# A change to a kernel

A Trainium2 kernel in raw Bass. Each change is traced through the code before it is run; then its result is given, and at the end why.

## The inputs

From the reference program:

~~~python
D_MODEL = 1024
BATCH = 1
SEQ = 1024
DEPTH = 1
HEAD_DIM = 64
N_HEADS_DIL = D_MODEL // (2 * HEAD_DIM)
N_HEADS_NA = D_MODEL // (2 * HEAD_DIM)
WIDTH_DIL = N_HEADS_DIL * HEAD_DIM
WIDTH_NA = N_HEADS_NA * HEAD_DIM
MIX_WIDTH = WIDTH_DIL + WIDTH_NA
DIL_PATTERNS = ((128, 1), (512, 4), (2048, 16))
DIL_BLOCK = 64
GRID_W = 64
NA_WIN_ROWS = 8
NA_WIN_COLS = 16
NA_Q_ROWS = 4
NA_Q_COLS = 16
NA_K_COLS = 32
N_GROUPS = 4
EXPERTS_PER_GROUP = 4
N_EXPERTS = N_GROUPS * EXPERTS_PER_GROUP
TOP_K_EXPERT = 2
D_EXPERT = 256
RMS_EPS = 1e-6
NEG_INF = -1e30
D_MIX = D_MODEL
EPS = 1e-6
GLA_HEADS = 4
GLA_DV_TOTAL = D_MIX // 2
GLA_DK_TOTAL = GLA_DV_TOTAL // 2
GLA_DK = GLA_DK_TOTAL // GLA_HEADS
GLA_DV = GLA_DV_TOTAL // GLA_HEADS
GLA_LOW_RANK = 16
GLA_GATE_NORM = 16.0
GLA_CHUNK = 64
S5_WIDTH = D_MIX // 4
S5_GROUP = 16
S5_GROUPS = S5_WIDTH // S5_GROUP
S5_STATE = 64
S5_DT_MIN = 1e-3
S5_DT_MAX = 1e-1
RG_WIDTH = D_MIX // 4
RG_HEADS = 4
RG_HEAD_DIM = RG_WIDTH // RG_HEADS
def setup_inputs(seed=0):
    out = dict(first_inputs(seed))
    for name, value in second_inputs(seed + 1).items():
        if name != "x":
            out[name + "_2"] = value
    return out
def setup_inputs(seed=0):
    import zlib
    import numpy as np
    out = dict(_drawn_inputs(seed))
    spreads = {}
    factors = {'b_group': 5.342,
     'b_router': 3.451,
     's5_lambda_re_2': 200.0,
     's5_lambda_im_2': 34.92,
     's5_log_dt_2': 30.344,
     's5_c_re_2': 21.416,
     's5_b_re_2': 8.0,
     's5_b_im_2': 8.0,
     's5_c_im_2': 8.0}
    for name, (base, spread) in spreads.items():
        noise = np.random.default_rng([zlib.crc32(name.encode()), seed]).standard_normal(out[name].shape)
        drawn = base * np.exp(spread * noise) if base else spread * noise
        out[name] = __import__('jax').numpy.asarray(drawn.astype(out[name].dtype))
    for name, factor in factors.items():
        out[name] = (out[name] * factor).astype(out[name].dtype)
    return out
~~~

## The kernel

This version passes the check below. Parts that the changes do not touch are left out, as marked.

~~~python
import concourse.bass as bass
from concourse import mybir
from contextlib import ExitStack
import numpy as np
P = 128
S = 1024
D = 1024
NT = D // P
HALF = 512
DH = 64
NH = 16
NEG = -1e30
EPS = 1e-6
SLOTS = 4
RING = 4
STRIP = 1920
NF, NI = 7 * P, 5 * P
N_EXP, N_GRP, EPG = 16, 4, 4
F_EXP = 256
NBLK = 2 * S // P + N_EXP - 1
# ... lines 21 to 26 stand in the diff
_at = 0
for _name, _n in (("norm_mix", 8), ("g_out", 8), ("norm_ffn", 8), ("norm_final", 8), ("attn_norm", 8),
                  ("gk_bias", 2), ("gla_norm", 1), ("lam_re", 8), ("lam_im", 8), ("log_dt", 8), ("s5_d", 2),
                  ("b_glu", 2), ("s5_norm", 2), ("rg_w", 8), ("rg_cb", 2), ("rg_ba", 2), ("rg_bx", 2),
                  ("rg_lam", 2), ("rg_norm", 2), ("mlp_norm", 8), ("ff_w", 3 * FF), ("ff_cb", FF), ("final_norm", 8)):
# ... lines 32 to 43 left out
def build(nc, xT, params, w_in, w_out, w_moe, w_in2, w_out2, w_up, w_down, dil_strip, na_strip, s5_b, s5_c, out):
    f32, i32, u32 = mybir.dt.float32, mybir.dt.int32, mybir.dt.uint32
    ALU, ACT, AX = mybir.AluOpType, mybir.ActivationFunctionType, mybir.AxisListType
    x_slots = nc.dram_tensor("x_slots", (NBLK * P, D), f32, kind="Internal").ap()
    y_slots = nc.dram_tensor("y_slots", (NBLK * P, D), f32, kind="Internal").ap()
    ctx = ExitStack()
    with ctx:
        def sb(name, shape, dt=f32):
# ... lines 52 to 60 stand in the diff
        s5p = sb("s5p", [P, 26, 8])
        sp4 = sb("sp4", [P, 2])
        epsc = sb("epsc", [P, 1])
        negm = sb("negm", [P, 4])
        den = sb("den", [P, 4])
# ... lines 66 to 71 stand in the diff
            return cst[:, MCOLS[name] + c:MCOLS[name] + c + n]
        ones, ident = mat("ones"), mat("ident")
        mix_ones = ones
        w_loaded = [sem(f"w_loaded{i}") for i in range(RING)]
        mm_done = sem("mm_done")
        x_loaded = [sem(f"x_loaded{i}") for i in range(4)]
        cst_loaded = sem("cst_loaded")
        strip_loaded = [sem(f"strip_loaded{i}") for i in range(2)]
        x_again = sem("x_again")
        s5_loaded = sem("s5_loaded")
        zero_set, slots_zeroed, x_scattered = sem("zero_set"), sem("slots_zeroed"), sem("x_scattered")
        expert_dma = [sem(f"expert_dma{i}") for i in range(XBUF)]
        expert_loaded, blocks_done = sem("expert_loaded"), sem("blocks_done")
        block_loaded = [sem(f"block_loaded{i}") for i in range(2)]
        y_stored = [sem(f"y_stored{i}") for i in range(3)]
        y_gathered = [sem(f"y_gathered{i}") for i in range(4)]
        member_ready, rank_read, dispatch_ready, xtm_ready = (
            sem("member_ready"), sem("rank_read"), sem("dispatch_ready"), sem("xtm_ready"))
        xT_ready, up_ready, hT_ready, y_ready, ysum_ready = (
            sem("xT_ready"), sem("up_ready"), sem("hT_ready"), sem("y_ready"), sem("ysum_ready"))
        ysum_added = sem("ysum_added")
# ... lines 93 to 98 stand in the diff
        h_ready = sem("h_ready")
        gdiff_ready, gexp_done, tdiff_ready, texp_done = (
            sem("gdiff_ready"), sem("gexp_done"), sem("tdiff_ready"), sem("texp_done"))
        silu_ready = sem("silu_ready")
        in2_ready = sem("in2_ready")
        qz_ready, onep_ready, s5v_ready, pool_link, s5c_ready = (sem(n) for n in ("qz_ready", "onep_ready", "s5v_ready", "pool_link", "s5c_ready"))
        conv_ready, gates_ready, tanh_ready, root_ready, ggate_ready, rg_ready = (
            sem("conv_ready"), sem("gates_ready"), sem("tanh_ready"), sem("root_ready"), sem("ggate_ready"), sem("rg_ready"))
        s5b_ready, s5bT_ready, s5x_ready, s5y_ready, s5g_ready, s5s_ready, s5_ready = (
            sem("s5b_ready"), sem("s5bT_ready"), sem("s5x_ready"), sem("s5y_ready"), sem("s5g_ready"), sem("s5s_ready"), sem("s5_ready"))
        s5in_ready, gk_biased, gexps_used, decay_ready, gk_abs, gk_exp, gk_ln, bc_ready, gexps, gprods, klT_ready, state_ready, intra_ready, o_ready, gsilu, gla_ready = (
            sem(n) for n in ("s5in_ready", "gk_biased", "gexps_used", "decay_ready", "gk_abs", "gk_exp", "gk_ln", "bc_ready", "gexps", "gprods", "klT_ready", "state_ready",
                             "intra_ready", "o_ready", "gsilu", "gla_ready"))
        conv0_ready, conv1_ready, gelu_ready, ffact_ready = (
            sem("conv0_ready"), sem("conv1_ready"), sem("gelu_ready"), sem("ffact_ready"))
        dve_link, act_link = sem("dve_link"), sem("act_link")
# ... lines 115 to 125 stand in the diff
            return at[0] - k
        norms = []
        sq_base = [0]
# ... lines 129 to 144 stand in the diff
        use_s, use_t, use_o = {}, {}, {}
        for t in range(NU + LAG_O):
            if t < NU:
                use_s[t] = take(1)
            if 0 <= t - LAG_T < NU:
# ... lines 150 to 159 stand in the diff
        use_x, use_g, use_y, use_h = {}, {}, {}, {}
        for t in range(NBLK + 2):
            for lag, of in ((0, use_x), (1, use_g), (2, use_y), (1, use_h)):
                if 0 <= t - lag < NBLK:
                    of[t - lag] = take(1)
        P_YSUM = take(8)
# ... lines 166 to 186 left out
        P_KLT = take(2)
        P_KV = take(8)
        P_SC = take(4)
        P_O = []
        n_gla = []
        for h in range(4):
# ... lines 193 to 201 stand in the diff
        for u in range(NU):
            emptied[use_s[u]], emptied[use_t[u]], emptied[use_o[u]] = (scores_ready, u + 1), (pT_ready, u + 1), (heads_done, u + 1)
        emptied[P_ROUTE], emptied[P_RANK] = (gdiff_ready, 1), (rank_read, 1)
        for b in range(NBLK):
            emptied[use_x[b]], emptied[use_g[b]] = (xT_ready, b + 1), (up_ready, b + 1)
            emptied[use_h[b]], emptied[use_y[b]] = (hT_ready, b + 1), (y_ready, b + 1)
        for m in range(8):
            emptied[P_OUT + m] = (h_ready, m + 1)
# ... lines 210 to 216 stand in the diff
        for m in range(19):
            emptied[MAIN[m]] = (in2_ready, m + 1)
        for m in range(2):
            emptied[P_S5T + m] = (s5bT_ready, m + 1)
            emptied[P_GLU + m] = (s5s_ready, m + 1)
            emptied[P_GK + m] = (gk_biased, m + 1)
            emptied[P_KLT + m] = (klT_ready, m + 1)
        for m in range(4):
            emptied[P_RG[m]] = (gates_ready, m + 1)
# ... lines 226 to 236 stand in the diff
            return W[:, p0:p0 + 2, :]
        EC, ES, TA, TB = [Wp[19], Wp[21]], [Wp[20], Wp[22]], Wp[23], Wp[24]
# ... lines 239 to 245 stand in the diff
              "w2": (368, 8), "t4": (376, 32), "v4b": (408, 32), "c4": (440, 32), "tm": (472, 8), "gs": (480, 8),
              "t5": (488, 32), "nblk": (520, 16), "ends": (536, 16), "start": (552, 16), "fe": (568, NBLK), "fq": (600, NBLK),
              "s1": (640, 128), "s2": (768, 128), "member": (896, 128), "p1": (1024, 8), "p2": (1032, 8),
              "p1i": (1040, 8), "p2i": (1048, 8), "wait_i": (1056, NBLK), "page_i": (1088, NBLK), "ends_i": (1120, 16),
              "tot": (1152, 128), "base": (1280, 144), "cmp": (1424, 16 * NBLK), "ntok": (1936, 16)}
        routing = W[:, 8:10, :].rearrange("p a b -> p (a b)")
# ... lines 252 to 260 left out
        xw = W[:, 13:13 + XBUF * XPG, :].rearrange("p a b -> p (a b)")
        YG = [Wp[13 + i] for i in range(4)]
        @block.sync
        def _(sp):
            def experts():
                for e in range(N_EXP):
                    if e == 0:
                        sp.wait_ge(mm_done, done(use_o[NU - 1]))
                        sp.wait_ge(heads_done, NU)
                    if e == 2:
                        sp.wait_ge(mm_done, done(P_RANK - 1))
                    if e >= XBUF:
                        if e == XBUF:
                            sp.wait_ge(dispatch_ready, 1)
                        sp.wait_ge(blocks_done, sp.value_load(R("ends_i")[0:1, e - XBUF:e - XBUF + 1].bitcast(i32), min_val=1, max_val=NBLK + 1))
                    sp.dma_start(xw[:, (e % XBUF) * XPG * S:(e % XBUF + 1) * XPG * S], w_moe[e]).then_inc(expert_dma[e % XBUF], 16)
                    if e >= 1:
                        sp.wait_ge(expert_dma[(e - 1) % XBUF], 16 * ((e - 1) // XBUF + 1))
                        sp.sem_inc(expert_loaded, 1)
                sp.wait_ge(expert_dma[(N_EXP - 1) % XBUF], 16 * ((N_EXP - 1) // XBUF + 1))
                sp.sem_inc(expert_loaded, 1)
            for i in range(4):
                sp.dma_start(hT[:, 2 * i:2 * i + 2, :], xT[:, 2 * i:2 * i + 2, :]).then_inc(x_loaded[i], 16)
                if i == 0:
                    sp.dma_start(cst[:], params).then_inc(cst_loaded, 16)
            for u, src in enumerate(units):
# ... lines 287 to 298 stand in the diff
            sp.wait_ge(out_stored, 16 * NT)
        STRIPS = [hT[:, 0:2, :].rearrange("p a b -> p (a b)")[:, 0:STRIP],
                  hT[:, 2:4, :].rearrange("p a b -> p (a b)")[:, 0:STRIP]]
        SB = [hT[:, 4, :], hT[:, 5, :], W[:, 24, :]]
        PT = [hT[:, 6, :], hT[:, 7, :]]
# ... lines 304 to 329 stand in the diff
                for name in ("p1i", "p2i"):
                    pool.indirect_dma_start(x_slots, bass.IndirectOffsetOnAxis(ap=R(name)[:, tt:tt + 1].bitcast(u32), axis=0),
                                            Wp[tt], None, bounds_check=NBLK * P - 1, oob_is_err=True).then_inc(x_scattered, 16)
            pool.wait_ge(x_scattered, 16 * 2 * NT)
            for b in range(NBLK):
                if b >= 2:
                    pool.wait_ge(mm_done, done(use_x[b - 2]))
                pool.dma_start(XB[b % 2], x_slots[b * P:(b + 1) * P, :]).then_inc(block_loaded[b % 2], 16)
            for i in range(3):
                pool.wait_ge(y_stored[i], 16 * ((NBLK - i + 2) // 3))
            pool.wait_ge(mm_done, done(use_y[NBLK - 1]))
            for tt in range(NT):
                for r, name in enumerate(("p1i", "p2i")):
# ... lines 343 to 345 left out
                    pool.indirect_dma_start(YG[k], None, y_slots, bass.IndirectOffsetOnAxis(ap=R(name)[:, tt:tt + 1].bitcast(u32), axis=0),
                                            bounds_check=NBLK * P - 1, oob_is_err=True).then_inc(y_gathered[k], 16)
            pool.wait_ge(ysum_ready, NT)
            pool.dma_start(W[:, 10:12, :], s5_b).then_inc(s5_loaded, 16)
            pool.dma_start(Wp[18][:, 0:512], s5_c).then_inc(s5_loaded, 16)
            links = [0]
            def link(ins):
                links[0] += 1
                ins.then_inc(pool_link, 1)
                pool.wait_ge(pool_link, links[0])
            for j in range(8):
# ... lines 357 to 361 left out
                link(pool.tensor_tensor(QB, vr, es, ALU.mult))
                pool.tensor_tensor(vr, vr, ec, ALU.mult)
# ... lines 364 to 369 stand in the diff
                if n >= SLOTS:
                    pe.wait_ge(*emptied[n - SLOTS])
                return PS[n % SLOTS]
            def unit(u):
                pe.wait_ge(w_loaded[u % RING], 16 * (u // RING + 1))
                return ring[:, u % RING, :]
            def column_tile(u, n, rhs, kt=NT):
                ps, w = slot(n), unit(u)
                for half in range(2):
                    for k in range(kt):
                        mm = pe.matmul(ps[:, half * HALF:(half + 1) * HALF], w[:, k * P:(k + 1) * P],
# ... lines 381 to 386 stand in the diff
                    for k in range(NT):
                        mm = pe.matmul(ps[:, tt * P:(tt + 1) * P], lhs[k][:, tt * P:(tt + 1) * P],
                                       w[:, k * P:(k + 1) * P], start=(k == 0), stop=(k == NT - 1))
                mm.then_inc(mm_done, 1)
            def norm(c):
                ps = slot(c["use"])
                for t in range(c["tiles"]):
                    pe.wait_ge(sq_ready, c["sq0"] + t + 1)
                    for half in range(2):
                        mm = pe.matmul(ps[:, half * HALF:(half + 1) * HALF], ones,
                                       c["scratch"][t % 2][:, half * HALF:(half + 1) * HALF],
                                       start=(t == 0), stop=(t == c["tiles"] - 1))
# ... lines 399 to 415 stand in the diff
                                   k[:, c0:c1], start=True, stop=True)
                mm.then_inc(mm_done, 1)
# ... lines 418 to 433 left out
            pe.wait_ge(qkv_ready, 24)
            for t in range(NU + LAG_O):
                if t < NU:
                    scores(t)
                if 0 <= t - LAG_T < NU:
                    turn(t - LAG_T)
                if 0 <= t - LAG_O < NU:
# ... lines 441 to 449 stand in the diff
            for tt in range(NT):
                for k in range(NT):
                    mm = pe.matmul(ps[:, tt * 20:(tt + 1) * 20], Bp[k][:, tt * P:(tt + 1) * P],
# ... lines 453 to 462 left out
            pe.matmul(ps[:, HALF:HALF + P], ones, R("member"), start=True, stop=True).then_inc(mm_done, 1)
# ... lines 464 to 506 left out
            pe.wait_ge(normed, n_att2["index"] + 1)
# ... lines 508 to 607 left out
            for h in range(4):
# ... lines 609 to 612 left out
                for tt in range(NT):
                    o = ps[:, tt * P:(tt + 1) * P]
                    mm = pe.matmul(o, vv[:, tt, h * P:(h + 1) * P], Mp[h][:, tt * P:(tt + 1) * P], start=True, stop=False)
                    for c in range(2):
# ... lines 617 to 619 left out
                        mm = pe.matmul(ps[:, n * CH:(n + 1) * CH], states[m][r0:r0 + DH, n, :],
                                       Wp[PG_Q + m][r0:r0 + DH, n * CH:(n + 1) * CH], start=False, stop=(c == 1))
                mm.then_inc(mm_done, 1)
                norm(n_gla[h])
            pe.wait_ge(gla_ready, 4)
# ... lines 625 to 646 stand in the diff
            links = [0]
            def link(ins):
                links[0] += 1
                ins.then_inc(act_link, 1)
                act.wait_ge(act_link, links[0])
            def norm(c, gate=None):
                for t in range(c["tiles"]):
                    if gate is not None:
                        gate(t)
                    if c["sq0"] + t >= 2:
# ... lines 657 to 671 stand in the diff
                act.wait_ge(mm_done, done(n))
                ps = PS[n % SLOTS]
                if m < 16:
                    dst, src = Wp[m], ps[:, :]
                else:
                    dst = W[:, 16:24, (m - 16) * P:(m - 15) * P]
                    src = ps[:, :].rearrange("p (a b) -> p a b", a=NT)
                act.activation(dst, src, ACT.Copy, scale=DH ** -0.5 if m < 8 else 1.0).then_inc(qkv_ready, 1)
# ... lines 680 to 684 left out
                               accum_out=den[:, u % 4:u % 4 + 1]).then_inc(exp_done, 1)
            def copy_pT(u):
# ... lines 687 to 694 stand in the diff
            for t in range(NU + LAG_T):
                if t < NU:
                    expo(t)
                if t >= LAG_T:
                    copy_pT(t - LAG_T)
            def heads_gate(t):
# ... lines 701 to 706 stand in the diff
            act.wait_ge(gdiff_ready, 1)
            act.activation(R("gd"), R("gd"), ACT.Exp).then_inc(gexp_done, 1)
            act.wait_ge(tdiff_ready, 1)
            act.activation(R("d1"), R("d1"), ACT.Exp).then_inc(texp_done, 1)
            for tt in range(NT):
                act.wait_ge(mm_done, done(P_XTM + tt))
                act.activation(Wp[tt], PS[(P_XTM + tt) % SLOTS][:, :], ACT.Copy).then_inc(xtm_ready, 1)
            act.wait_ge(x_scattered, 16 * 2 * NT)
            def block_xT(b):
# ... lines 716 to 718 left out
                act.activation(XT[b % 2], PS[use_x[b] % SLOTS][:, :], ACT.Copy).then_inc(xT_ready, 1)
            def block_silu(b):
# ... lines 721 to 723 left out
                act.activation(SG[b % 2], PS[use_g[b] % SLOTS][:, 0:F_EXP], ACT.Silu).then_inc(silu_ready, 1)
# ... lines 725 to 734 left out
            def fin1_gate(t):
                act.wait_ge(normed, n_fin1["index"] + 1)
            norm(n_att2, fin1_gate)
            act.wait_ge(normed, n_att2["index"] + 1)
# ... lines 739 to 742 left out
            def take_out(count=1):
                for _ in range(count):
# ... lines 745 to 748 left out
                    if m < 14:
                        dst, src = dsts[m], ps[:, :]
                    elif m < 18:
                        dst, src = vdst[:, :, (m - 14) * P:(m - 13) * P], ps[:, :].rearrange("p (a b) -> p a b", a=NT)
                    else:
                        dst, src = Bp[0][0:16, :], ps[0:16, :]
                    act.activation(dst, src, ACT.Copy, scale=DH ** -0.5 if m in (6, 7) else 1.0).then_inc(in2_ready, 1)
            take_out(6)
            for c in range(2):
                act.wait_ge(mm_done, done(P_S5T + c))
                act.activation(BT[c], PS[(P_S5T + c) % SLOTS][:, :], ACT.Copy).then_inc(s5bT_ready, 1)
# ... lines 760 to 781 left out
            for c in range(2):
                n = P_GLU + c
                act.wait_ge(mm_done, done(n))
                act.activation(Wp[22 - c], PS[n % SLOTS][:, :], ACT.Sigmoid, bias=par("b_glu", c)).then_inc(s5s_ready, 1)
# ... lines 786 to 805 left out
            for m in range(2):
                n = P_KLT + m
                act.wait_ge(mm_done, done(n))
                act.activation(Wp[21 + m], PS[n % SLOTS][:, :], ACT.Copy).then_inc(klT_ready, 1)
            for h in range(4):
                act.activation(Wp[PG_G + h], Wp[PG_G + h], ACT.Silu).then_inc(gsilu, 1)
            for h in range(4):
# ... lines 813 to 816 left out
                act.activation(n_gla[h]["src"][0], PS[n % SLOTS][:, :], ACT.Copy).then_inc(o_ready, 1)
                act.wait_ge(o_ready, h + 1)
                norm(n_gla[h])
# ... lines 820 to 827 stand in the diff
                act.activation(Wp[22 + j % 3], PS[n % SLOTS][:, :], ACT.Identity, bias=par("ff_cb", j),
# ... lines 829 to 836 stand in the diff
            links = [0]
            def link(ins):
                links[0] += 1
                ins.then_inc(dve_link, 1)
                dve.wait_ge(dve_link, links[0])
            def norm(c, last=None):
                r = c["scratch"][2]
                dve.wait_ge(std_ready, c["index"] + 1)
# ... lines 845 to 850 stand in the diff
                        ins.then_inc(last, 1)
                if last is None:
# ... lines 853 to 859 stand in the diff
                return small[:, free.pop(0), :]
            def ts(out, a, s1, s2, op0, op1=ALU.bypass):
                if s2 is None:
# ... lines 863 to 867 left out
            def tt_(out, a, b, op, signal=None):
                ins = dve.tensor_tensor(out, a, b, op)
                if signal is None:
                    link(ins)
                else:
                    ins.then_inc(signal, 1)
# ... lines 874 to 1004 left out
            def head_out(u):
# ... lines 1006 to 1009 left out
                dve.tensor_copy(Bp[h // 2][r0:r0 + DH, i * P:(i + 1) * P], PS[n % SLOTS][0:DH, 0:P]).then_inc(heads_done, 1)
# ... lines 1011 to 1019 left out
            def add_to_h(n0, base):
                for m in range(8):
                    dve.wait_ge(mm_done, done(n0 + m))
                    dve.tensor_tensor(Hp[m], PS[(n0 + m) % SLOTS][:, :], Hp[m], ALU.add).then_inc(h_ready, 1)
# ... lines 1024 to 1036 left out
            dve.tensor_tensor(v3("gd", 4), g4, bc("gm", 4), ALU.subtract).then_inc(gdiff_ready, 1)
# ... lines 1038 to 1053 left out
            dve.tensor_tensor(R("d1"), R("m2"), R("m1"), ALU.subtract).then_inc(tdiff_ready, 1)
# ... lines 1055 to 1072 left out
            base = R("base")
# ... lines 1074 to 1104 left out
            dve.sem_inc(blocks_done, 1)
            dve.wait_ge(x_scattered, 16 * 2 * NT)
            def block_up(b):
# ... lines 1108 to 1110 left out
                dve.tensor_tensor(HA[b % 2], PS[use_g[b] % SLOTS][:, F_EXP:2 * F_EXP], SG[b % 2], ALU.mult).then_inc(up_ready, 1)
            def block_hT(b):
# ... lines 1113 to 1115 left out
                dve.tensor_copy(HAT[b % 2], PS[use_h[b] % SLOTS][:, 0:F_EXP]).then_inc(hT_ready, 1)
            def block_y(b):
                dve.wait_ge(mm_done, done(use_y[b]))
                dve.sem_inc(blocks_done, 1)
                if b >= 3:
                    dve.wait_ge(y_stored[b % 3], 16 * (b // 3))
                dve.tensor_copy(YB[b % 3], PS[use_y[b] % SLOTS][:, :]).then_inc(y_ready, 1)
# ... lines 1123 to 1126 left out
            for tt in range(NT):
# ... lines 1128 to 1135 left out
                cols = hT[:, :, tt * P:(tt + 1) * P]
# ... lines 1137 to 1142 left out
            for j in range(8):
                cols = slice(j * P, (j + 1) * P)
# ... lines 1145 to 1147 left out
            for j in range(8):
                cols = slice(j * P, (j + 1) * P)
# ... lines 1150 to 1156 left out
            for c in range(2):
# ... lines 1158 to 1160 left out
                for s_ in range(1, 4):
                    ins = dve.scalar_tensor_tensor(out=y[:, s_:S], in0=x[:, 0:S - s_], scalar=par("rg_w", 2 * (3 - s_) + c),
# ... lines 1163 to 1165 left out
                    else:
                        ins.then_inc(conv_ready, 1)
# ... lines 1168 to 1187 left out
            def s5_out(j):
                r = slice(32 * (j % 4), 32 * (j % 4) + 32)
                dve.wait_ge(mm_done, done(P_CX[j]))
                dve.tensor_tensor(YS[j // 4][r, :], PS[P_CX[j] % SLOTS][r, :], YS[j // 4][r, :], ALU.add).then_inc(s5y_ready, 1)
            for j in range(8):
# ... lines 1193 to 1219 left out
                dve.tensor_tensor_scan(vi, rr.to_broadcast([P, S]), vi, 0.0, ALU.mult, ALU.add).then_inc(s5v_ready, 1)
# ... lines 1221 to 1250 left out
            dve.tensor_tensor(chunks(ex), b3, mid, ALU.subtract).then_inc(bc_ready, 1)
            dve.wait_ge(gexps, 1)
            link(dve.tensor_tensor(pair(4), q, ex, ALU.mult))
            dve.tensor_tensor(chunks(ex), mid, b3, ALU.subtract).then_inc(gexps_used, 1)
            dve.wait_ge(gexps, 2)
            link(dve.tensor_tensor(pair(19), k, ex, ALU.mult))
            dve.tensor_tensor(chunks(ex), end, b3, ALU.subtract).then_inc(gexps_used, 1)
# ... lines 1258 to 1287 left out
            for h in range(4):
# ... lines 1289 to 1293 left out
                for tt_ in range(NT):
                    cols = slice(tt_ * P, (tt_ + 1) * P)
                    last = dve.copy_predicated(Mp[h][:, cols], causal, PS[n % SLOTS][:, cols])
                last.then_inc(intra_ready, 1)
            for h in range(4):
                norm_c = n_gla[h]
                norm(norm_c)
                dve.wait_ge(gsilu, h + 1)
# ... lines 1302 to 1320 stand in the diff
    ad = np.abs(d)
    count = ((ad <= 64).astype(int) + ((d % 4 == 0) & (ad <= 256)) + (d % 16 == 0))
    base = np.where(count > 0, np.log(np.maximum(count, 1)), NEG)
    slopes = 2.0 ** -np.arange(1, 9)
    return np.stack([np.where(count > 0, base - s * ad, NEG) for s in slopes]).astype(np.float32)
# ... lines 1326 to 1336 left out
    return np.ascontiguousarray(np.concatenate([full, inner], axis=2))
# ... lines 1338 to 1340 left out
def pack(i):
    f = np.float32
    def tiles(v):
# ... lines 1344 to 1346 left out
    def put(name, a, cols=PCOLS):
        a = np.asarray(a, f)
        cst[:a.shape[0], cols[name]:cols[name] + a.shape[1]] = a
    put("norm_mix", tiles(i["norm_mix_g"][0]))
    put("g_out", np.concatenate([tiles(i["g_out_dil"][0]), tiles(i["g_out_na"][0])], 1))
    put("norm_ffn", tiles(i["norm_ffn_g"][0]))
# ... lines 1353 to 1368 left out
    put("mlp_norm", tiles(i["mlp_norm_2"][0]))
# ... lines 1370 to 1393 left out
    cols = {"dil": [w[:, 512 * n:512 * (n + 1)] for n in range(3)], "na": [w[:, 1536 + 512 * n:1536 + 512 * (n + 1)] for n in range(3)]}
    w_in = column_units(np.concatenate([cols["dil"][0], cols["na"][0], cols["dil"][1], cols["na"][1], cols["dil"][2], cols["na"][2]], 1))
    gate, up = (np.asarray(i[n][0]).reshape(N_EXP, NT, P, F_EXP) for n in ("w_gate", "w_up"))
    gu = np.concatenate([gate, up], 3).transpose(0, 2, 1, 3).reshape(N_EXP, P, 4 * S)
    dn = np.asarray(i["w_down"][0]).reshape(N_EXP, 2, P, D).transpose(0, 2, 1, 3).reshape(N_EXP, P, 2 * S)
    moe = np.concatenate([gu, dn], 2)
    w_in2 = column_units(np.concatenate([w2[:, 1808:2064], w2[:, 2064:2320], w2[:, 1552:1808], w2[:, 0:512], w2[:, 1024:1536], w2[:, 512:1024]], 1))
# ... lines 1401 to 1407 stand in the diff
        for n, part in enumerate(("re", "im")):
            bm[r:r + 64, n, j, c0:c0 + 16] = i[f"s5_b_{part}_2"][0][g]
            cm[r:r + 64, n, j, (g % 2) * 16:(g % 2) * 16 + 16] = i[f"s5_c_{part}_2"][0][g].T
    return {
        "xT": np.ascontiguousarray(x.T.reshape(NT, P, S).transpose(1, 0, 2)),
# ... lines 1413 to 1428 left out
~~~

## The check

Each version is built for the chip and then run in the instruction-level simulator with its race detector on. The run must end, and the outputs must be finite and agree with the reference within bounds. A version can fail by a data race, a semaphore race, a deadlock, NaN or inf, wrong values, a read of memory that it has not written, or a refusal by the build. The simulator fills memory that was never written with NaN and refuses most reads of bytes that still belong to an earlier tile.

## Change 1, to the kernel above

~~~diff
--- before.py
+++ after.py
@@ -21,6 +21,12 @@
 XPG = 6
 XBUF = 3
 FF = 22
+FF_GROUPS = [range(0, 6), range(6, 12), range(12, 18), range(18, FF)]
+FF_KEEP = 7
+FFN_STEPS = [("up", j) for j in FF_GROUPS[0]]
+for _g in range(4):
+    _next = list(FF_GROUPS[_g + 1]) if _g < 3 else []
+    FFN_STEPS += [("up", j) for j in _next[:1]] + [("down", _g)] + [("up", j) for j in _next[1:]]
 CH = 64
 NCH = S // CH
 PCOLS = {}
@@ -52,9 +58,13 @@
             return ctx.enter_context(nc.sbuf_tensor(name, shape, dt))
         def sem(name):
             return ctx.enter_context(nc.semaphore(name))
+        f32r = mybir.dt.float32r
+        with ExitStack() as second:
+            hTr = [second.enter_context(nc.sbuf_tensor(f"hT_part{t}", [P, S], f32r)) for t in range(NT)]
+            Wr = [second.enter_context(nc.sbuf_tensor(f"work_part{t}", [P, S], f32r)) for t in range(37)]
         hT = sb("hT", [P, NT, S])
+        W = sb("work", [P, 37, S])
         ring = sb("ring", [P, RING, NT * P])
-        W = sb("work", [P, 37, S])
         bT = W[:, 29:37, :]
         cst = sb("cst", [P, NCOL])
         small = sb("small", [P, 40, 8])
@@ -66,6 +76,9 @@
         rden = sb("rden", [P, 4])
         decay = sb("decay", [P, 2, NCH])
         PS = [ctx.enter_context(nc.psum_tensor(f"ps{i}", [P, S], f32)) for i in range(SLOTS)]
+        BHI = [Wr[29 + t][:, :] for t in range(NT)]
+        WHI, WLO = [Wr[25][:, :], Wr[27][:, :]], [Wr[26][:, :], Wr[28][:, :]]
+        WHI_F = [a.bitcast(f32) for a in WHI]
         def par(name, c=0, n=1):
             return cst[:, PCOLS[name] + c:PCOLS[name] + c + n]
         def mat(name, c=0, n=P):
@@ -93,6 +106,9 @@
         out_stored = sem("out_stored")
         sq_ready, sq_used, std_ready, normed = sem("sq_ready"), sem("sq_used"), sem("std_ready"), sem("normed")
         eps_set = sem("eps_set")
+        whi_ready, wlo_ready = sem("whi_ready"), sem("wlo_ready")
+        xn_ready, xhi_ready, xlo_ready = sem("xn_ready"), sem("xhi_ready"), sem("xlo_ready")
+        prod_ready, ffhi_ready = sem("prod_ready"), sem("ffhi_ready")
         qkv_ready = sem("qkv_ready")
         scores_ready, exp_done, probs_ready, pT_ready, heads_done = (
             sem("scores_ready"), sem("exp_done"), sem("probs_ready"), sem("pT_ready"), sem("heads_done"))
@@ -115,11 +131,16 @@
         final_ready = sem("final_ready")
         units = [w_in[n] for n in range(24)] + [w_out[n] for n in range(8)]
         units += [w_in2[n] for n in range(18)] + [w_out2[n] for n in range(8)]
-        units += [w_up[n] for n in range(2 * FF)] + [w_down[n] for n in range(24)]
+        for what, i in FFN_STEPS:
+            if what == "up":
+                units += [w_up[2 * i], w_up[2 * i + 1]]
+            else:
+                units += [w_down[8 * i + m, :, 0:len(FF_GROUPS[i]) * P] for m in range(8)]
         U_IN, U_OUT, U_IN2 = 0, 24, 32
         U_OUT2 = U_IN2 + 18
         U_UP = U_OUT2 + 8
-        U_DOWN = U_UP + 2 * FF
+        split_units = list(range(0, U_IN2)) + list(range(U_UP, len(units)))
+        split_of = {u: n for n, u in enumerate(split_units)}
         at = [0]
         def take(k):
             at[0] += k
@@ -129,16 +150,20 @@
         emptied = {}
         def done(n):
             return n + 1 - sum(c["use"] < n for c in norms)
-        def add_norm(src, gain, dst, scratch, tiles, use):
+        split_base = [0]
+        def add_norm(src, gain, dst, scratch, tiles, use, parts=None, shared_root=True):
             norms.append(dict(src=src, gain=gain, dst=dst, scratch=scratch, tiles=tiles, use=use, sq0=sq_base[0],
-                              index=len(norms)))
+                              index=len(norms), parts=parts, xn0=split_base[0], shared_root=shared_root))
+            if parts:
+                split_base[0] += tiles
             sq_base[0] += tiles
             emptied[use] = (std_ready, len(norms))
             return norms[-1]
         Hp = [hT[:, t, :] for t in range(NT)]
         Bp = [bT[:, t, :] for t in range(NT)]
         Wp = [W[:, t, :] for t in range(29)]
-        n_mix = add_norm(Hp, "norm_mix", Bp, Wp[22:25], 8, take(1))
+        n_mix = add_norm(Hp, "norm_mix", [Wp[20], Wp[21]] * 4, Wp[22:25], 8, take(1),
+                         parts=(BHI, [hTr[t][:, :] for t in range(NT)]))
         U_QKV = take(24)
         LAG_T, LAG_O = 2, 3
         NU = NH * NT
@@ -150,10 +175,12 @@
                 use_t[t - LAG_T] = take(1)
             if 0 <= t - LAG_O < NU:
                 use_o[t - LAG_O] = take(1)
-        n_dil = add_norm(Bp[0:4], "g_out", Bp[0:4], Wp[16:19], 4, take(1))
-        n_na = add_norm(Bp[4:8], "g_out", Bp[4:8], Wp[19:22], 4, take(1))
+        YHI, YLO = [Wr[t][:, :] for t in range(8)], [Wr[8 + t][:, :] for t in range(8)]
+        n_dil = add_norm(Bp[0:4], "g_out", Bp[0:4], Wp[16:19], 4, take(1), parts=(YHI[0:4], YLO[0:4]))
+        n_na = add_norm(Bp[4:8], "g_out", Bp[4:8], Wp[19:22], 4, take(1), parts=(YHI[4:8], YLO[4:8]),
+                        shared_root=False)
         P_OUT = take(8)
-        n_ffn = add_norm(Hp, "norm_ffn", Bp, Wp[10:13], 8, take(1))
+        n_ffn = add_norm(Hp, "norm_ffn", Bp, Wp[16:19], 8, take(1))
         P_ROUTE = take(1)
         P_XTM = take(8)
         P_RANK = take(1)
@@ -193,9 +220,18 @@
             P_O.append(take(1))
             n_gla.append(add_norm([Wp[4 + h] if h < 2 else Wp[17 + h]], "gla_norm", [Bp[h]], [Wp[8 + 13 * (h % 2)], None, Wp[9]], 1, take(1)))
         P_OUT2 = take(8)
-        n_mlp = add_norm(Hp, "mlp_norm", Bp, Wp[22:25], 8, take(1))
-        P_UP = take(2 * FF)
-        P_DOWN = take(8)
+        XLO = [Wr[t][:, :] for t in range(8)]
+        n_mlp = add_norm(Hp, "mlp_norm", [Wp[20], Wp[21]] * 4, Wp[22:25], 8, take(1), parts=(BHI, XLO))
+        P_UP, P_DOWN = {}, {}
+        for what, i in FFN_STEPS:
+            if what == "up":
+                P_UP[i] = take(2)
+            else:
+                P_DOWN[i] = take(8)
+        group_of = {j: g for g, group in enumerate(FF_GROUPS) for j in group}
+        FHI = [Wr[8 + i][:, :] for i in range(FF_KEEP)]
+        FHI_F = [a.bitcast(f32) for a in FHI]
+        FLO = [Wr[8 + FF_KEEP + i][:, :] for i in range(FF_KEEP)]
         n_fin2 = add_norm(Hp, "final_norm", Hp, Wp[22:25], 8, take(1))
         for m in range(24):
             emptied[U_QKV + m] = (qkv_ready, m + 1)
@@ -210,7 +246,8 @@
             emptied[P_XTM + m] = (xtm_ready, m + 1)
             emptied[P_YSUM + m] = (ysum_ready, m + 1)
             emptied[P_OUT2 + m] = (h_ready, 8 + m + 1)
-            emptied[P_DOWN + m] = (h_ready, 16 + m + 1)
+            for g in range(4):
+                emptied[P_DOWN[g] + m] = (h_ready, 16 + 8 * g + m + 1)
             emptied[P_KV + m] = (state_ready, m + 1)
             emptied[P_BU[m]] = emptied[P_BU[m] + 1] = (s5in_ready, m + 1)
             emptied[P_CX[m]] = (s5y_ready, m + 1)
@@ -226,11 +263,13 @@
             emptied[P_SC + m] = (intra_ready, m + 1)
             emptied[P_O[m]] = (o_ready, m + 1)
         for j in range(FF):
-            emptied[P_UP + 2 * j] = (conv1_ready, j + 1)
-            emptied[P_UP + 2 * j + 1] = (ffact_ready, j + 1)
+            emptied[P_UP[j]] = (conv1_ready, j + 1)
+            emptied[P_UP[j] + 1] = (prod_ready, j + 1)
         unit_use = [U_QKV + m for m in range(24)] + [P_OUT + m for m in range(8)]
         unit_use += MAIN[0:18]
-        unit_use += [P_OUT2 + m for m in range(8)] + [P_UP + j for j in range(2 * FF)] + [P_DOWN + j // 3 for j in range(24)]
+        unit_use += [P_OUT2 + m for m in range(8)]
+        for what, i in FFN_STEPS:
+            unit_use += [P_UP[i], P_UP[i] + 1] if what == "up" else [P_DOWN[i] + m for m in range(8)]
         Mp = Wp[25:29]
         PG_U, PG_RX, PG_RG, PG_Q, PG_K, PG_V, PG_G = 0, 2, 4, 6, 8, 10, 14
         def pair(p0):
@@ -239,7 +278,6 @@
         VR, VI, QA, QB = [Wp[25], Wp[10]], [Wp[26], Wp[11]], Wp[12], Wp[13]
         BT, YS = [Wp[27], Wp[28]], [Wp[4], Wp[5]]
         cmat = Wp[18][:, 0:512].rearrange("p (c j n) -> p c j n", c=2, j=8)
-        QZ = [Wp[25], Wp[26]]
         block = ctx.enter_context(nc.Block())
         RV = {"L": (0, 160), "gd": (160, 32), "oh": (192, 32), "gm": (224, 8), "gw": (232, 8), "v4": (240, 32),
               "o1": (272, 32), "o2": (304, 32), "m1": (336, 8), "m2": (344, 8), "d1": (352, 8), "w1": (360, 8),
@@ -287,12 +325,14 @@
                 if u == U_OUT:
                     sp.wait_ge(zero_set, 1)
                     for b in range(NBLK):
-                        sp.dma_start(x_slots[b * P:(b + 1) * P, :], hT[:, 7, :]).then_inc(slots_zeroed, 16)
+                        sp.dma_start(x_slots[b * P:(b + 1) * P, :], Wp[28]).then_inc(slots_zeroed, 16)
                 if u == U_IN2 + RING:
                     experts()
-                if u >= RING:
+                if u >= RING and u - RING in split_of:
+                    sp.wait_ge(wlo_ready, split_of[u - RING] + 1)
+                elif u >= RING:
                     sp.wait_ge(mm_done, done(unit_use[u - RING]))
-                sp.dma_start(ring[:, u % RING, :], src).then_inc(w_loaded[u % RING], 16)
+                sp.dma_start(ring[:, u % RING, 0:src.shape[-1]], src).then_inc(w_loaded[u % RING], 16)
             for t in range(NT):
                 sp.wait_ge(final_ready, t + 1)
                 sp.dma_start(out[:, t, :], hT[:, t, :]).then_inc(out_stored, 16)
@@ -304,26 +344,34 @@
         @block.gpsimd
         def _(pool):
             pool.memset(epsc[:], EPS).then_inc(eps_set, 1)
-            pool.wait_ge(normed, n_mix["index"] + 1)
-            pool.memset(QZ[0][DH:P, :], 0.0)
-            pool.memset(QZ[1][0:DH, :], 0.0)
+            def split(n):
+                u = split_units[n]
+                cols = units[u].shape[-1]
+                pool.wait_ge(w_loaded[u % RING], 16 * (u // RING + 1))
+                if n >= 2:
+                    pool.wait_ge(mm_done, done(unit_use[split_units[n - 2]]))
+                w = ring[:, u % RING, 0:cols]
+                pool.tensor_copy(WHI[n % 2][:, 0:cols], w).then_inc(whi_ready, 1)
+                pool.wait_ge(whi_ready, n + 1)
+                pool.tensor_tensor(WLO[n % 2][:, 0:cols], w, WHI_F[n % 2][:, 0:cols], ALU.subtract).then_inc(wlo_ready, 1)
+            for n in range(24):
+                split(n)
+            pool.wait_ge(mm_done, done(U_QKV + 23))
+            pool.memset(Wp[28], 0.0).then_inc(zero_set, 1)
             for h in range(NH):
-                r = slice((h % 2) * DH, (h % 2 + 1) * DH)
-                if h == 0:
-                    pool.wait_ge(qkv_ready, 8)
-                else:
-                    if h >= 2:
-                        pool.wait_ge(mm_done, done(use_s[NT * (h - 1) - 1]))
-                pool.tensor_copy(QZ[h % 2][r, :], Wp[h // 2][r, :]).then_inc(qz_ready, 1)
                 if h >= 2:
                     pool.wait_ge(scores_ready, NT * (h - 1))
                 if h < 8:
                     pool.dma_start(STRIPS[h % 2], dil_strip[h]).then_inc(strip_loaded[h % 2], 16)
                 else:
                     pool.dma_start(STRIPS[h % 2][:, 0:NF + NI], na_strip[h - 8]).then_inc(strip_loaded[h % 2], 16)
+            pool.wait_ge(slots_zeroed, 16 * NBLK)
+            split(24)
+            split(25)
             pool.wait_ge(heads_done, NU)
             pool.dma_start(hT[:], xT).then_inc(x_again, 16)
-            pool.wait_ge(slots_zeroed, 16 * NBLK)
+            for n in range(26, 32):
+                split(n)
             pool.wait_ge(dispatch_ready, 1)
             for tt in range(NT):
                 pool.wait_ge(xtm_ready, tt + 1)
@@ -364,6 +412,9 @@
                 link(pool.tensor_tensor(vi, vi, ec, ALU.mult))
                 pool.tensor_tensor(vr, vr, QA, ALU.subtract)
                 pool.tensor_tensor(vi, vi, QB, ALU.add).then_inc(s5x_ready, 1)
+            pool.wait_ge(mm_done, done(P_O[3]))
+            for n in range(32, len(split_units)):
+                split(n)
         @block.tensor
         def _(pe):
             def slot(n):
@@ -381,6 +432,32 @@
                                        rhs[k][:, half * HALF:(half + 1) * HALF], start=(k == 0), stop=(k == kt - 1))
                         if half == 1 and k == kt - 1:
                             mm.then_inc(mm_done, 1)
+            def parts_tile(u, n, hi, lo, ready=None, base=0):
+                ps, s = slot(n), split_of[u]
+                pe.wait_ge(wlo_ready, s + 1)
+                whi, wlo = WHI[s % 2], WLO[s % 2]
+                for half in range(2):
+                    c = slice(half * HALF, (half + 1) * HALF)
+                    for k in range(len(hi)):
+                        if ready is not None and half == 0:
+                            pe.wait_ge(ready, base + k + 1)
+                        w = slice(k * P, (k + 1) * P)
+                        pe.matmul(ps[:, c], whi[:, w], hi[k][:, c], start=(k == 0), stop=False)
+                        pe.matmul(ps[:, c], whi[:, w], lo[k][:, c], start=False, stop=False)
+                        mm = pe.matmul(ps[:, c], wlo[:, w], hi[k][:, c], start=False, stop=(k == len(hi) - 1))
+                mm.then_inc(mm_done, 1)
+            def parts_token_tile(u, n, hi, lo):
+                ps, s = slot(n), split_of[u]
+                pe.wait_ge(wlo_ready, s + 1)
+                whi, wlo = WHI[s % 2], WLO[s % 2]
+                for tt in range(NT):
+                    c = slice(tt * P, (tt + 1) * P)
+                    for k in range(NT):
+                        w = slice(k * P, (k + 1) * P)
+                        pe.matmul(ps[:, c], hi[k][:, c], whi[:, w], start=(k == 0), stop=False)
+                        pe.matmul(ps[:, c], hi[k][:, c], wlo[:, w], start=False, stop=False)
+                        mm = pe.matmul(ps[:, c], lo[k][:, c], whi[:, w], start=False, stop=(k == NT - 1))
+                mm.then_inc(mm_done, 1)
             def token_tile(u, n, lhs):
                 ps, w = slot(n), unit(u)
                 for tt in range(NT):
@@ -399,17 +476,16 @@
                     mm.then_inc(sq_used, 1)
             pe.wait_ge(cst_loaded, 16)
             norm(n_mix)
-            pe.wait_ge(normed, n_mix["index"] + 1)
             for m in range(16):
-                column_tile(U_IN + m, U_QKV + m, Bp)
+                parts_tile(U_IN + m, U_QKV + m, *n_mix["parts"], xlo_ready if m == 0 else None, n_mix["xn0"])
             for m in range(16, 24):
-                token_tile(U_IN + m, U_QKV + m, Bp)
+                parts_token_tile(U_IN + m, U_QKV + m, *n_mix["parts"])
             def scores(u):
                 h, i = u // NT, u % NT
                 k0, k1 = key_tiles(h, i)
                 ps = slot(use_s[u])
-                q, k = QZ[h % 2], Wp[8 + h // 2]
-                pe.wait_ge(qz_ready, h + 1)
+                r = slice((h % 2) * DH, (h % 2 + 1) * DH)
+                q, k = Wp[h // 2][r, :], Wp[8 + h // 2][r, :]
                 for c0 in range(k0 * P, k1 * P, HALF):
                     c1 = min(c0 + HALF, k1 * P)
                     mm = pe.matmul(ps[:, c0 - k0 * P:c1 - k0 * P], q[:, i * P:(i + 1) * P],
@@ -441,9 +517,8 @@
                     mix(t - LAG_O)
             norm(n_dil)
             norm(n_na)
-            pe.wait_ge(normed, n_na["index"] + 1)
             for m in range(8):
-                column_tile(U_OUT + m, P_OUT + m, Bp)
+                parts_tile(U_OUT + m, P_OUT + m, YHI, YLO, xlo_ready if m == 0 else None, n_dil["xn0"])
             norm(n_ffn)
             pe.wait_ge(normed, n_ffn["index"] + 1)
             ps = slot(P_ROUTE)
@@ -625,22 +700,18 @@
             for m in range(8):
                 column_tile(U_OUT2 + m, P_OUT2 + m, Bp)
             norm(n_mlp)
-            pe.wait_ge(normed, n_mlp["index"] + 1)
-            for j in range(2 * FF):
-                column_tile(U_UP + j, P_UP + j, Bp)
-            pe.wait_ge(ffact_ready, FF)
-            for m in range(8):
-                ps = slot(P_DOWN + m)
-                for half in range(2):
-                    for c in range(3):
-                        if half == 0:
-                            unit(U_DOWN + 3 * m + c)
-                        w = ring[:, (U_DOWN + 3 * m + c) % RING, :]
-                        for k in range(8 if c < 2 else 6):
-                            kk = 8 * c + k
-                            mm = pe.matmul(ps[:, half * HALF:(half + 1) * HALF], w[:, k * P:(k + 1) * P],
-                                           Wp[kk][:, half * HALF:(half + 1) * HALF], start=(kk == 0), stop=(kk == FF - 1))
-                mm.then_inc(mm_done, 1)
+            u = U_UP
+            for what, i in FFN_STEPS:
+                if what == "up":
+                    for n in range(2):
+                        parts_tile(u + n, P_UP[i] + n, BHI, XLO, xlo_ready if u + n == U_UP else None, n_mlp["xn0"])
+                    u += 2
+                else:
+                    group = FF_GROUPS[i]
+                    hi, lo = [FHI[j % FF_KEEP] for j in group], [FLO[j % FF_KEEP] for j in group]
+                    for m in range(8):
+                        parts_tile(u + m, P_DOWN[i] + m, hi, lo, ffact_ready if m == 0 else None, group[0])
+                    u += 8
             norm(n_fin2)
         @block.scalar
         def _(act):
@@ -657,15 +728,20 @@
                         act.wait_ge(sq_used, c["sq0"] + t - 1)
                     act.activation(c["scratch"][t % 2], c["src"][t], ACT.Square).then_inc(sq_ready, 1)
                 act.wait_ge(sq_used, c["sq0"] + c["tiles"])
-                if c["index"]:
+                if c["index"] and c["shared_root"]:
                     act.wait_ge(normed, c["index"])
                 act.activation(c["scratch"][2], PS[c["use"] % SLOTS][:, :], ACT.Sqrt, bias=epsc[:],
                                scale=1.0 / (P * c["tiles"])).then_inc(std_ready, 1)
+            def norm_parts(c):
+                for t in range(c["tiles"]):
+                    act.wait_ge(xn_ready, c["xn0"] + t + 1)
+                    act.activation(c["parts"][0][t], c["dst"][t], ACT.Copy).then_inc(xhi_ready, 1)
             act.wait_ge(eps_set, 1)
             def x_gate(t):
                 if t % 2 == 0:
                     act.wait_ge(x_loaded[t // 2], 16)
             norm(n_mix, x_gate)
+            norm_parts(n_mix)
             act.wait_ge(normed, 1)
             for m in range(24):
                 n = U_QKV + m
@@ -687,8 +763,6 @@
                 k0, k1 = key_tiles(u // NT, u % NT)
                 n = use_t[u]
                 act.wait_ge(mm_done, done(n))
-                if u == 1:
-                    act.wait_ge(slots_zeroed, 16 * NBLK)
                 if u >= 2:
                     act.wait_ge(mm_done, done(use_o[u - 2]))
                 act.activation(PT[u % 2][:, 0:(k1 - k0) * P], PS[n % SLOTS][:, 0:(k1 - k0) * P], ACT.Copy).then_inc(pT_ready, 1)
@@ -701,6 +775,8 @@
                 act.wait_ge(heads_done, NU)
             norm(n_dil, heads_gate)
             norm(n_na, heads_gate)
+            norm_parts(n_dil)
+            norm_parts(n_na)
             def h_gate(t):
                 act.wait_ge(h_ready, t + 1)
             norm(n_ffn, h_gate)
@@ -820,8 +896,9 @@
             def out2_gate(t):
                 act.wait_ge(h_ready, 8 + t + 1)
             norm(n_mlp, out2_gate)
+            norm_parts(n_mlp)
             for j in range(FF):
-                n = P_UP + 2 * j
+                n = P_UP[j]
                 act.wait_ge(mm_done, done(n))
                 if j >= 3:
                     act.wait_ge(ffact_ready, j - 2)
@@ -829,8 +906,12 @@
                                scale=par("ff_w", 2 * FF + j)).then_inc(conv0_ready, 1)
                 act.wait_ge(conv1_ready, j + 1)
                 act.activation(Wp[22 + j % 3], Wp[22 + j % 3], ACT.Gelu_apprx_tanh).then_inc(gelu_ready, 1)
+                act.wait_ge(prod_ready, j + 1)
+                if j >= FF_KEEP:
+                    act.wait_ge(mm_done, done(P_DOWN[group_of[j - FF_KEEP]] + 7))
+                act.activation(FHI[j % FF_KEEP], Wp[22 + j % 3], ACT.Copy).then_inc(ffhi_ready, 1)
             def down_gate(t):
-                act.wait_ge(h_ready, 16 + t + 1)
+                act.wait_ge(h_ready, 16 + 8 * 3 + t + 1)
             norm(n_fin2, down_gate)
         @block.vector
         def _(dve):
@@ -845,6 +926,20 @@
                 link(dve.reciprocal(r, r))
                 for t in range(c["tiles"]):
                     g = par(c["gain"], t + (4 if c is n_na else 0))
+                    if c["parts"]:
+                        n = c["xn0"] + t
+                        dve.scalar_tensor_tensor(out=c["dst"][t], in0=c["src"][t], scalar=g, in1=r,
+                                                 op0=ALU.mult, op1=ALU.mult).then_inc(xn_ready, 1)
+                        dve.wait_ge(xn_ready, n + 1)
+                        dve.wait_ge(xhi_ready, n + 1)
+                        ins = dve.tensor_tensor(c["parts"][1][t], c["dst"][t], c["parts"][0][t].bitcast(f32), ALU.subtract)
+                        if t < c["tiles"] - 1:
+                            ins.then_inc(xlo_ready, 1)
+                            continue
+                        ins.then_inc(xlo_ready, 1)
+                        dve.wait_ge(xlo_ready, n + 1)
+                        dve.sem_inc(normed, 1)
+                        return
                     ins = dve.scalar_tensor_tensor(out=c["dst"][t], in0=c["src"][t], scalar=g, in1=r,
                                                    op0=ALU.mult, op1=ALU.mult)
                     if last is not None:
@@ -853,7 +948,6 @@
                     ins.then_inc(normed, 1)
                     dve.wait_ge(normed, c["index"] + 1)
             norm(n_mix)
-            dve.memset(hT[:, 7, :], 0.0).then_inc(zero_set, 1)
             dve.wait_ge(cst_loaded, 16)
             free = list(range(40))
             def tmp():
@@ -1302,19 +1396,23 @@
                 dve.tensor_tensor(Bp[h], Bp[h], Wp[PG_G + h], ALU.mult).then_inc(gla_ready, 1)
             add_to_h(P_OUT2, 8)
             norm(n_mlp)
-            for j in range(FF):
-                n = P_UP + 2 * j
+            for what, i in FFN_STEPS:
+                if what == "down":
+                    add_to_h(P_DOWN[i], 16 + 8 * i)
+                    continue
+                j, n = i, P_UP[i]
                 y, x = Wp[22 + j % 3], PS[n % SLOTS]
                 dve.wait_ge(conv0_ready, j + 1)
                 link(dve.scalar_tensor_tensor(out=y[:, 1:S], in0=x[:, 0:S - 1], scalar=par("ff_w", FF + j), in1=y[:, 1:S],
                                               op0=ALU.mult, op1=ALU.add))
                 dve.scalar_tensor_tensor(out=y[:, 2:S], in0=x[:, 0:S - 2], scalar=par("ff_w", j), in1=y[:, 2:S],
                                          op0=ALU.mult, op1=ALU.add).then_inc(conv1_ready, 1)
-                dve.wait_ge(conv1_ready, j + 1)
                 dve.wait_ge(gelu_ready, j + 1)
                 dve.wait_ge(mm_done, done(n + 1))
-                dve.tensor_tensor(Wp[j], PS[(n + 1) % SLOTS][:, :], y, ALU.mult).then_inc(ffact_ready, 1)
-            add_to_h(P_DOWN, 16)
+                dve.tensor_tensor(y, PS[(n + 1) % SLOTS][:, :], y, ALU.mult).then_inc(prod_ready, 1)
+                dve.wait_ge(prod_ready, j + 1)
+                dve.wait_ge(ffhi_ready, j + 1)
+                dve.tensor_tensor(FLO[j % FF_KEEP], y, FHI_F[j % FF_KEEP], ALU.subtract).then_inc(ffact_ready, 1)
             norm(n_fin2, final_ready)
 def dilated_strips():
     d = np.arange(STRIP)[None, :] - 896 - np.arange(P)[:, None]
@@ -1401,7 +1499,7 @@
     up_u = column_units(i["w_up_2"][0])
     w_up = np.stack([up_u[j // 2 + (j % 2) * FF] for j in range(2 * FF)])
     down = column_units(np.concatenate([i["w_down_2"][0], np.zeros((2 * P, D), f)], 0))
-    w_down = np.ascontiguousarray(down.reshape(8, P, 3, NT * P).transpose(0, 2, 1, 3).reshape(24, P, NT * P))
+    w_down = np.ascontiguousarray(down.reshape(8, P, 4, 6 * P).transpose(2, 0, 1, 3).reshape(32, P, 6 * P))
     bm, cm = np.zeros((P, 2, 8, P), f), np.zeros((P, 2, 8, 32), f)
     for g in range(16):
         r, j, c0 = (g % 2) * 64, g // 2, (g % 8) * 16
~~~

### Trace

1. Hunks in order.
- Constants: `FF_GROUPS`, `FF_KEEP = 7`, `FFN_STEPS`.
- Allocation: `hT_part*` and `work_part*` (float32r) are opened and closed before `hT` and `W`; `ring` moves behind `W`.
- Aliases: `BHI` = tiles 29..36, `WHI` = 25, 27, `WLO` = 26, 28. New semaphores.
- Units: interleaved FFN, `split_units`, `U_DOWN` gone.
- Norms: `parts`; n_mix writes through tiles 20, 21; YHI = tiles 0..7, YLO = 8..15; n_ffn scratch moves from `Wp[10:13]` to `Wp[16:19]`; n_mlp and the PSUM maps change.
- `QZ` removed; the zero source is `Wp[28]`.
- sync: the ring gate for split units becomes `wlo_ready`.
- gpsimd: `split(n)`. tensor: `parts_tile`, `parts_token_tile`, q read by 64-row slices.
- scalar and vector: hi and lo parts, the FFN in groups. Host: w_down as 32 units of 768 columns.

2. Aliasing. The parts take 8 × 4096 = 32768 bytes, then 37 × 4096 = 151552 bytes per partition. `hT` and then `W` have the same sizes in the same order, so `Wr[t]` covers `Wp[t]` provided that the closed context returns its space. The move of `ring` behind `W` serves this. The total is unchanged.

3. n_mix. For t = 0, DVE writes Wp[20] (`xn_ready` 1), ACT waits for 1 and writes BHI[0] (`xhi_ready` 1), and DVE then writes hTr[0] over Hp[0], already consumed by its own product. For t = 2, Wp[20] is rewritten after `xhi_ready` 1 was met and after DVE's earlier read. For t = 7, `xlo_ready` reaches 8 and `normed` rises by one. PE waits for 1..8 in the first tile. ACT's QKV copies wait for `normed` 1, so V does not reach tiles 20..24 early. Closed.

4. Does n_na block n_dil? ACT runs both norms before `norm_parts(n_dil)`. With `shared_root=False` n_na skips `act.wait_ge(normed, ...)`; the roots lie in different tiles (18 and 21), so nothing is overwritten. xn0 values are 0, 8, 12, 16, and PE waits for 9..16 in the first tile of the out projection. Closed.

5. Do split and loading deadlock? SP at u = 24 waits for `zero_set`; pool needs units 0..23 only, all issued. Pool then serves strips, waits for `slots_zeroed` (DMAs SP issued at u = 24) and splits 24, 25. SP at u = 28 waits for `wlo_ready` 25, which split(24) gives. split(26) waits for P_OUT+0, whose weights came from split(24). No cycle. The zero DMAs from `Wp[28]` are complete before split(25) writes it.

6. The gate in front of `experts()`. It is called at `u == U_IN2 + RING` = 36, after the trip u = 35. Before the change, trip 35 waited on `mm_done` for `unit_use[31]` = P_OUT+7. Now 31 is in `split_of`, so the trip waits for `wlo_ready` ≥ 32. split(31) itself waits for `mm_done, done(unit_use[split_units[29]])`, which is P_OUT+5. When SP enters `experts()`, therefore, only P_OUT+0..5 are known complete.

7. Where does expert 0 land? `xw = W[:, 13:13 + XBUF * XPG, :]`, with XPG = 6 and XBUF = 3, is tiles 13..30; e = 0 fills tiles 13..18. Its own gates are `mm_done, done(use_o[NU - 1])` and `heads_done, NU`, both met before the out projection. Does anybody still use 13..18? YLO[5..7] = Wr[13..15], and `parts_tile(U_OUT + m, ..., YHI, YLO, ...)` reads them in every m, through `lo[k]` with k = 5, 6, 7. For m = 6 and 7 these reads are not ordered before the DMA write. In fact m = 7 needs `wlo_ready` 32, the very value that releases SP, so its reads start alongside the transfer. Nothing orders the two.

8. A second user of the same tiles: n_ffn's scratch is now `Wp[16:19]`. ACT writes squares to 16 and 17 after `h_ready`, PE reads them, ACT writes the root to 18 and DVE reads it for eight tiles. The last square needs `h_ready` 8, hence P_OUT+7. Could SP be held until then? Only e = 2 waits for `done(P_RANK - 1)`; e = 0 and e = 1 do not. The DMA into 16..18 is unordered with all of n_ffn. The former scratch 10..12 lay below tile 13. The suspicion stands: a data race on SBUF.

9. Could the transfer happen to be late? SP has only ring loads at u = 32..35 before it, waiting for `wlo_ready` 29..32; it does not wait for those loads' completion except at e ≥ 1. No wait of SP names these reads.

10. Expert 1 covers 19..24: n_na's scratch and root. The root's last read by DVE precedes `xlo_ready` 16, which P_OUT+0 waited for. Closed. Expert 2 covers 25..30, behind P_RANK−1, so the WHI and WLO reads of the out projection are over.

11. FFN. split(32) waits for P_O[3], the last printed PE reader of Mp (25..28). FHI is 8..14, FLO 15..21. At j = 7 ACT waits for P_DOWN[0]+7, and PE runs down 0 after up 6, before up 7. At j = 13 it waits for group 1, run after up 12. At j = 21, `group_of[14]` is 2, run after up 18. No cycle. The removed DVE wait on `conv1_ready` is covered by `gelu_ready`, since ACT waits for `conv1_ready` first.

12. Operands. hi and lo matmuls have both sides float32r, written by ACT, DVE or Pool under float32r views; Pool touches SBUF only. Scores use rows 0..63 or 64..127 for both q and k. Each slot is reused only after `emptied`. Nothing here stops the build on the printed lines.

13. Weighing. The race of steps 7 and 8 is present on every schedule as a missing order: expert 0's DMA into tiles 13..18 against PE's reads of YLO[5..7] for the last out tiles, and against ACT, PE and DVE in n_ffn's scratch. The race detector should report it before any output is compared. A lesser risk is the build's treatment of the overlaid float32r tensors. The forecast is a data race.

Verdict before the run: it fails with a data race (chance of passing: 6 in 100).

### Result

The version failed with a data race.

~~~text
RaceCondition: Single-core race (core 0)
WRITE(work) without proper synchronization with prior op READ(work_part13) which is PE instruction #4465, but this WRITE is only synchronized with PE instructions through #4448. The current op is SDMA packets on HWDGE queue of SP (qSPDynamicHW) engines 0,1,2,3,4,5,6,7,8,9,10,11,12,13,14,15 (#72 on engine 0).
Prior Instruction I-6594 :  PE Matmult out=[dt.float32@ps1_set:[[1024, 128], [1, 512]]] in=[dt.float32r@work_part13_set:[[1024, 128], [1, 512]], dt.float32r@work_part25_set+640:[[1024, 128], [1, 128]]] start_tensor_calc=False stop_tensor_calc=False tile_size=(128, 128) tile_position=(0, 0) 
Current Instruction I-159 :  SP DMACopy wait:S[heads_done]>=128 out=[dt.float32@work_set+13312:[[37888, 128], [1, 6144]]] in=[dt.float32@w_moe_set:[[6144, 128], [1, 6144]]] queue=qSPDynamicHW mode=Copy oob_is_err=True cce_op=AluOpType.bypass single_packet=False ant_dge_precooked=True  update:S[expert_dma0]+=16
~~~

## Trying a fix

Steps 6 to 8 found it: offset 13312 is tile 13, and the read pairs YLO[5] with `WHI[0]` at column 640, k = 5, likely P_OUT+6. SP's order stops at #4448, before #4465. Expert 0 needs a gate behind n_ffn's scratch too.

~~~diff
--- before.py
+++ after.py
@@ -306,4 +306,5 @@
                         sp.wait_ge(mm_done, done(use_o[NU - 1]))
                         sp.wait_ge(heads_done, NU)
+                        sp.wait_ge(normed, n_ffn["index"] + 1)
                     if e == 2:
                         sp.wait_ge(mm_done, done(P_RANK - 1))
~~~

`normed` 4 follows `h_ready` 8, hence P_OUT+7, and the last use of tiles 16 to 18, so expert 0 comes after both sets of readers. No cycle arises: n_ffn needs units up to 31, issued before `experts()`, and no expert. DVE raises `normed` in order, so later counts are safe. No space is added. The remaining risk is a later fault in the FFN groups or values that the first one hid. Chance of passing: 80 in 100.

The patched version passed the check.

The patched version passed, though it was not run on a chip. The run confirms that the `normed` wait closes the reported race. The hazard on n_ffn's scratch was never reported alone, so that part rests on the code. DVE's calls of `norm(n_ffn)` and of the `add_to_h` before it stand in lines left out, so the order of `normed` 4 behind `h_ready` 8 is read from the printed helpers, the norm's index and ACT's `h_gate`. The patch cures the fault: `mm_done` of P_OUT+7 alone would still leave tiles 16 to 18 open. Given up is the overlap of the first expert loads with the out projection's tail and n_ffn.

## Why change 1 failed

The rule: a DMA's write must be synchronized with every prior read of its bytes by compute instructions, here PE's matmuls; the Trainium skill's overview page calls unsynchronized concurrent access to the same memory a real hazard. Before the change, trip 35 waited for `mm_done` of P_OUT+7, the out projection read `Bp`, tiles 29..36, and n_ffn's scratch lay below tile 13. A chip would be exposed too: the weights can replace lo parts still to be read. Not run.

The trace in hindsight. The forecast of a data race was right; steps 6 and 7 decided it. On one clause of step 9: at e ≥ 1 SP waits on `expert_dma`, which counts the expert loads; no printed wait of SP names `w_loaded`. The forecast did not rest on it. Step 8's second fault, n_ffn's scratch in 16..18 under expert 0, is sound by the code but not named by the message; the patched version holds expert 0 until n_ffn's `normed`, which covers it. The condition in step 2 and the doubt in step 13 about the overlaid float32r tensors are settled: the version built, and the message treats `work_part13` as bytes of `work` that the DMA overwrites. Step 11 rested partly on printed readers only, with lines left out; the later pass is consistent with it.

To carry over. When a ring gate changes from the consumer's completion to that of a helper engine, recompute which consumer step later DMAs on that queue are ordered behind. Check it against every tile those DMAs overwrite, including operands and scratch newly placed there.
